# A change to a kernel

A Trainium2 kernel in Tile. Each change is traced through the code before it is run; then its result is given, and at the end why.

## The inputs

From the reference program:

~~~python
D_MODEL = 1024
BATCH = 1
SEQ = 1024
DEPTH = 1
EPS = 1e-6
CHUNK = 64
GLA_HEADS = 4
GLA_DK = 128
GLA_DV = 256
GLA_QK = GLA_HEADS * GLA_DK
GLA_V = GLA_HEADS * GLA_DV
GLA_GATE_RANK = 16
GLA_GATE_TEMP = 16.0
RET_HEADS = 4
RET_DK = 256
RET_DV = 512
RET_QK = RET_HEADS * RET_DK
RET_V = RET_HEADS * RET_DV
ROPE_BASE = 10000.0
IN_SPLITS = (GLA_QK, GLA_QK, GLA_V, GLA_V, GLA_GATE_RANK, RET_QK, RET_QK, RET_V, RET_V, D_MODEL, D_MODEL)
D_IN = sum(IN_SPLITS)
N_GROUPS = 4
EXPERTS_PER_GROUP = 8
N_EXPERTS = N_GROUPS * EXPERTS_PER_GROUP
TOP_K_IN_GROUP = 2
EXPERT_HIDDEN = 512
EXPERT_BLOCK = 128
kernel_name = "hybrid_gla_retnet_hmoe_block"
_drawn_inputs = setup_inputs
def setup_inputs(seed: int = 0) -> dict:
    key = jax.random.key(seed)
    ks = jax.random.split(key, 24)
    f32 = jnp.float32
    def nrm(k, shape, scale):
        return jax.random.normal(k, shape, f32) * scale
    x = jax.random.normal(ks[0], (BATCH, SEQ, D_MODEL), f32)
    offsets = jax.random.randint(ks[1], (BATCH, 1), 0, 512)
    positions = (jnp.arange(SEQ, dtype=jnp.int32)[None, :] + offsets).astype(jnp.int32)
    return {
        "x": x,
        "positions": positions,
        "norm_mix_w": 1.0 + nrm(ks[2], (DEPTH, D_MODEL), 0.02),
        "w_in": nrm(ks[3], (DEPTH, D_MODEL, D_IN), D_MODEL ** -0.5),
        "gla_gk_up": nrm(ks[4], (DEPTH, GLA_GATE_RANK, GLA_QK), GLA_GATE_RANK ** -0.5),
        "gla_gk_bias": nrm(ks[5], (DEPTH, GLA_QK), 0.1),
        "gla_norm_w": 1.0 + nrm(ks[6], (DEPTH, GLA_DV), 0.02),
        "w_branch_gla": nrm(ks[7], (DEPTH, GLA_V, D_MODEL), GLA_V ** -0.5),
        "ret_norm_w": 1.0 + nrm(ks[8], (DEPTH, RET_V), 0.02),
        "w_branch_ret": nrm(ks[9], (DEPTH, RET_V, D_MODEL), RET_V ** -0.5),
        "w_out": nrm(ks[10], (DEPTH, D_MODEL, D_MODEL), D_MODEL ** -0.5),
        "norm_ffn_w": 1.0 + nrm(ks[11], (DEPTH, D_MODEL), 0.02),
        "router_group_w": nrm(ks[12], (DEPTH, D_MODEL, N_GROUPS), D_MODEL ** -0.5),
        "router_group_b": nrm(ks[13], (DEPTH, N_GROUPS), 0.01),
        "router_expert_w": nrm(ks[14], (DEPTH, N_GROUPS, D_MODEL, EXPERTS_PER_GROUP), D_MODEL ** -0.5),
        "router_expert_b": nrm(ks[15], (DEPTH, N_GROUPS, EXPERTS_PER_GROUP), 0.01),
        "expert_w_gate": nrm(ks[16], (DEPTH, N_EXPERTS, D_MODEL, EXPERT_HIDDEN), D_MODEL ** -0.5),
        "expert_w_up": nrm(ks[17], (DEPTH, N_EXPERTS, D_MODEL, EXPERT_HIDDEN), D_MODEL ** -0.5),
        "expert_w_down": nrm(ks[18], (DEPTH, N_EXPERTS, EXPERT_HIDDEN, D_MODEL), EXPERT_HIDDEN ** -0.5),
        "norm_final_w": 1.0 + nrm(ks[19], (D_MODEL,), 0.02),
    }
def setup_inputs(seed=0):
    import zlib
    import numpy as np
    out = dict(_drawn_inputs(seed))
    spreads = {}
    factors = {'gla_norm_w': 11.023,
     'ret_norm_w': 13.012,
     'router_group_b': 20.84,
     'router_expert_b': 15.628,
     'norm_final_w': 8.027,
     'norm_ffn_w': 3.246}
    for name, (base, spread) in spreads.items():
        noise = np.random.default_rng([zlib.crc32(name.encode()), seed]).standard_normal(out[name].shape)
        drawn = base * np.exp(spread * noise) if base else spread * noise
        out[name] = __import__('jax').numpy.asarray(drawn.astype(out[name].dtype))
    for name, factor in factors.items():
        out[name] = (out[name] * factor).astype(out[name].dtype)
    return out
~~~

## The kernel

This version passes the check below. Parts that the changes do not touch are left out, as marked.

~~~python
import numpy as np
import concourse.bass as bass
import concourse.tile as tile
from concourse import mybir
from concourse.bass import ds
import concourse._compat as _compat
def _warn_once_fixed(msg, *args, **kwargs):
    kwargs.pop("level", None)
_compat.warn_once_per_call_stack = _warn_once_fixed
_compat.log.warn_once_per_call_stack = _warn_once_fixed
bass.log.warn_once_per_call_stack = _warn_once_fixed
F32 = mybir.dt.float32
F32R = mybir.dt.float32r
BF16 = mybir.dt.bfloat16
I32 = mybir.dt.int32
AF = mybir.ActivationFunctionType
OP = mybir.AluOpType
AX = mybir.AxisListType
EPS = 1e-6
D = 1024
SEQ = 1024
HALF = 512
NEXP = 32
OFF_GQ, OFF_GK, OFF_GV, OFF_GG, OFF_GD = 0, 512, 1024, 2048, 3072
OFF_RQ, OFF_RK, OFF_RV, OFF_RG = 3088, 4112, 5136, 7184
OFF_MA, OFF_MB = 9232, 10256
GUARD = -60.0
BIG = 3.0e38
NSLOT = 36
NRAW = 2
_COLS = {}
_W = 0
# ... lines 33 to 36 left out
CONST_W = _W
def _const_table():
    t = np.zeros((128, CONST_W), np.float32)
    def put(name, a):
        o, w = _COLS[name]
        t[:, o:o + w] = np.asarray(a, np.float64).reshape(128, w).astype(np.float32)
# ... lines 43 to 45 left out
    put("strict", p[:, None] < p[None, :])
    put("iota", np.broadcast_to(p[None, :], (128, 128)))
    put("reset", np.broadcast_to((np.arange(512) % 128 != 0)[None, :], (128, 512)))
    g = 1.0 - 2.0 ** (-5.0 - np.arange(4))
    i = p[:, None, None] + 128 * np.arange(4)[None, None, :]
# ... lines 51 to 54 left out
    t[:, _COLS["theta"][0]] = np.float32(1.0) / (10000.0 ** ramp.astype(np.float64)).astype(np.float32)
    put("desc", np.broadcast_to(8 - np.arange(8), (128, 8)))
    dest = p[:, None, None] + 128 * np.arange(8)[None, :, None] + 0 * np.arange(2)[None, None, :]
    put("desth", dest // 32)
    put("destl", dest % 32)
    return t
TWO_PI = (6.283203125, -1.7818063497543335e-05, 2.430840251310684e-10)
PI = float(np.float32(np.pi))
def hybrid_block(tc, a, out, dbg=None):
    nc = tc.nc
    ACT, DVE, PE, POOL, SP = nc.scalar, nc.vector, nc.tensor, nc.gpsimd, nc.sync
    w_in = a["w_in"][0].rearrange("(k p) n -> p k n", p=128)
    w_bg = a["w_branch_gla"][0].rearrange("(k p) n -> p k n", p=128)
    w_br = a["w_branch_ret"][0].rearrange("(k p) n -> p k n", p=128)
    w_out = a["w_out"][0].rearrange("(k p) n -> p k n", p=128)
    x_t = a["x"][0].rearrange("(t p) d -> p t d", p=128)
    out_t = out[0].rearrange("(t p) d -> p t d", p=128)
    u2_d = tc.dram_tile([SEQ, D], F32, name="u2_d")
    h_d = tc.dram_tile([SEQ, D], F32, name="h_d")
    st_d = tc.dram_tile([4, 128, 2, 512], F32, name="st_d")
    sm_d = [tc.dram_tile([128, 8, HALF], F32, name=f"sm{i}_d") for i in range(2)]
    ma_d = tc.dram_tile([128, 8, HALF], F32, name="ma_d")
    vt_d = tc.dram_tile([1024, HALF], F32, name="vt_d")
    of_d = tc.dram_tile([HALF, 1024], F32, name="of_d")
    sf_d = tc.dram_tile([128, 4, 256], F32, name="sf_d")
    ix_d = tc.dram_tile([2, 128, NEXP], I32, name="ix_d")
    import contextlib
    top = contextlib.ExitStack()
    consts = top.enter_context(tc.tile_pool(name="consts", bufs=1))
    psum = top.enter_context(tc.tile_pool(name="psum", bufs=8, space=bass.MemoryType.PSUM))
    wraw = top.enter_context(tc.tile_pool(name="wraw", bufs=2))
    wsp = top.enter_context(tc.tile_pool(name="wsp", bufs=2))
    small = top.enter_context(tc.tile_pool(name="small", bufs=2))
    def bank(shape=(128, 512), dt=F32):
        return psum.tile(list(shape), dt, name="bank", tag="bank")
    ct = consts.tile([128, CONST_W], F32, name="ct")
    SP.dma_start(ct, a["consts"])
    def C(name):
        o, w = _COLS[name]
        return ct[:, o:o + w]
    ident, mask = C("ident"), C("mask")
    gneg = C("gneg").rearrange("p (h t) -> p h t", h=4)
# ... lines 97 to 100 left out
    def column(name, src, n):
        t = consts.tile([128, n], F32, name=name)
        SP.dma_start(t, src.rearrange("(n p) -> p n", p=128), allow_small_descriptors=True) if False else \
            SP.dma_start(t, src.rearrange("(n p) -> p n", p=128))
        return t
    def spread(name, src, n):
        t = consts.tile([128, n], F32, name=name)
        SP.dma_start(t, bass.AP(tensor=src.tensor, offset=src.offset, ap=[[0, 128], [1, n]]))
        return t
    nmix = column("nmix", a["norm_mix_w"][0], 8)
    gnw = column("gnw", a["gla_norm_w"][0], 2)
# ... lines 112 to 114 left out
    gku = consts.tile([16, 512], F32, name="gku")
    SP.dma_start(gku, a["gla_gk_up"][0])
    wr = consts.tile([128, 8, 36], F32, name="wr")
    SP.dma_start(wr[:, :, 0:4], a["router_group_w"][0].rearrange("(k p) n -> p k n", p=128))
    for g in range(4):
        SP.dma_start(wr[:, :, 4 + 8 * g:12 + 8 * g], a["router_expert_w"][0, g].rearrange("(k p) n -> p k n", p=128))
    rb = consts.tile([128, 36], F32, name="rb")
    t_ = a["router_group_b"]
    SP.dma_start(rb[:, 0:4], bass.AP(tensor=t_.tensor, offset=t_.offset, ap=[[0, 128], [1, 4]]))
    t_ = a["router_expert_b"]
    SP.dma_start(rb[:, 4:36], bass.AP(tensor=t_.tensor, offset=t_.offset, ap=[[0, 128], [1, 32]]))
    strict_b = consts.tile([128, 128], BF16, name="strict_b")
    DVE.tensor_copy(strict_b, C("strict"))
    ones_b = consts.tile([128, 128], BF16, name="ones_b")
    DVE.memset(ones_b, 1.0)
    s_gla = consts.tile([128, 4, 256], F32, name="s_gla")
    E_all = consts.tile([128, 2, 8, 32], F32, name="E_all")
    rk_all = consts.tile([128, 8, 2], F32, name="rk_all")
    bv = consts.tile([128, 8, 2, 6, 32], BF16, name="bv")
    vals = consts.tile([128, 8, 2, 6], BF16, name="vals")
# ... lines 135 to 137 left out
    base = consts.tile([128, 32], F32, name="base")
    DVE.memset(base, 0.0)
    flag_i = consts.tile([1, 2], I32, name="flag_i")
    def rsqrt(dst, src, n):
        t = small.tile([128, 16], I32, name="rs_i", tag="rs_i")[:, :n]
        y = small.tile([128, 16], F32, name="rs_y", tag="rs_y")[:, :n]
        b = small.tile([128, 16], F32, name="rs_b", tag="rs_b")[:, :n]
        DVE.tensor_scalar(t, src.bitcast(I32), 1, None, op0=OP.logical_shift_right)
        DVE.tensor_scalar(y.bitcast(I32), t, -1, 0x5f3759df, op0=OP.mult, op1=OP.add)
        for i in range(3):
            DVE.tensor_mul(b, y, y)
            DVE.scalar_tensor_tensor(b, b, -0.5, src, op0=OP.mult, op1=OP.mult)
            DVE.scalar_tensor_tensor(dst if i == 2 else y, b, 1.5, y, op0=OP.add, op1=OP.mult)
    def split(hi, lo, src, scale=None):
        if scale is None:
            ACT.copy(hi, src)
            DVE.tensor_sub(lo, src, hi.bitcast(F32))
        else:
            ACT.activation(hi, src, AF.Copy, scale=scale)
            DVE.scalar_tensor_tensor(lo, src, scale, hi.bitcast(F32), op0=OP.mult, op1=OP.subtract)
    class Acc:
        def __init__(self, ps, n):
            self.ps, self.n, self.i = ps, n, 0
        def add(self, lh, ll, rh, rl):
            for l, r in ((lh, rh), (lh, rl), (ll, rh)):
                PE.matmul(self.ps, l, r, start=self.i == 0, stop=self.i == 3 * self.n - 1)
                self.i += 1
    def load_w(src, kt, n, swap=False):
        raw = wraw.tile([128, kt, n], F32, name="w_raw", tag="w_raw")
        SP.dma_start(raw, src)
        if swap:
            hi = wsp.tile([128, kt, 2, n // 2], F32R, name="w_hi", tag="w_hi")
            lo = wsp.tile([128, kt, 2, n // 2], F32R, name="w_lo", tag="w_lo")
            r = raw.rearrange("p k (i two) -> p k two i", two=2)
            for t in range(2):
                split(hi[:, :, t, :], lo[:, :, t, :], r[:, :, t, :])
            hi, lo = (z.rearrange("p k two i -> p k (two i)") for z in (hi, lo))
        else:
            hi = wsp.tile([128, kt, n], F32R, name="w_hi", tag="w_hi")
            lo = wsp.tile([128, kt, n], F32R, name="w_lo", tag="w_lo")
            h = kt // 2
            for s in (slice(0, h), slice(h, kt)):
                split(hi[:, s], lo[:, s], raw[:, s])
        return hi, lo
    ypool = top.enter_context(tc.tile_pool(name="ypool", bufs=8))
    mixers = contextlib.ExitStack()
    upool = mixers.enter_context(tc.tile_pool(name="upool", bufs=1))
    trig = mixers.enter_context(tc.tile_pool(name="trig", bufs=1))
    cur = [mixers.enter_context(tc.tile_pool(name="slots", bufs=NSLOT))]
    def slot(shape=(128, 512), dt=F32):
        return cur[0].tile(list(shape), dt, name="slot", tag="slot")
    def sq_sum(dst, src, cols):
        j = small.tile([128, 512], BF16, name="junk", tag="junk")[:, :cols]
        ACT.activation(j, src, AF.Square, accum_out=dst)
    def rms_rows(rows):
        s2 = small.tile([128, 4, 2], F32, name="s2")
        ss = small.tile([128, 16], F32, name="ss")
        rstd = small.tile([128, 16], F32, name="rstd")
        for t in range(4):
            for c in range(2):
                sq_sum(s2[:, t, c:c + 1], rows[t][c], 512)
        DVE.tensor_add(ss[:, :4], s2[:, :, 0], s2[:, :, 1])
        DVE.tensor_scalar(ss[:, :4], ss[:, :4], 1.0 / D, EPS, op0=OP.mult, op1=OP.add)
        rsqrt(rstd[:, :4], ss[:, :4], 4)
        return rstd
    class Half:
        def __init__(self, half):
            self.half, self.tok0 = half, HALF * half
            self.x = x_t[:, 4 * half:4 * half + 4, :]
        def load_x(self):
            self.xn = [[slot(), slot()] for t in range(4)]
            for t in range(4):
                for c in range(2):
                    SP.dma_start(self.xn[t][c], self.x[:, t, 512 * c:512 * c + 512])
        def norm_x(self):
            xn = self.xn
            rstd = rms_rows(xn)
            for t in range(4):
                for c in range(2):
                    DVE.tensor_scalar(xn[t][c], xn[t][c], rstd[:, t:t + 1], None, op0=OP.mult)
        def turn_x(self):
            self.uh, self.ul = [], []
            for k in range(8):
                ps = bank()
                for t in range(4):
                    PE.transpose(ps[:, 128 * t:128 * t + 128], self.xn[t][k // 4][:, 128 * (k % 4):128 * (k % 4) + 128], ident)
                hi = upool.tile([128, HALF], F32R, name=f"uh{k}")
                lo = upool.tile([128, HALF], F32R, name=f"ul{k}")
                split(hi, lo, ps, nmix[:, k:k + 1])
                self.uh.append(hi)
                self.ul.append(lo)
        def feat(self, w, c0):
            ps = bank()
            acc = Acc(ps, 8)
            for k in range(8):
                acc.add(w[0][:, k, c0:c0 + 128], w[1][:, k, c0:c0 + 128], self.uh[k], self.ul[k])
            return ps
        def toks(self, w, part, accs):
            if part == 0:
                accs[:] = [Acc(bank(), 8) for t in range(4)]
            for t in range(4):
                for k in range(4):
                    s = slice(128 * t, 128 * t + 128)
                    accs[t].add(self.uh[4 * part + k][:, s], self.ul[4 * part + k][:, s], w[0][:, k, :], w[1][:, k, :])
        def gate(self, w, i, c):
            for j in range(2):
                ps = self.feat(w, 128 * j)
                s = slot()
                ACT.activation(s, ps, AF.Sigmoid)
                SP.dma_start(sm_d[i][:, 2 * c + j, :], s)
        def decay_in(self, w):
            ps = self.feat(w, 0)
            self.gd = slot((16, 512))
            ACT.copy(self.gd, ps[0:16, :])
        def decays(self):
            self.la, self.ep, self.en = [], [], []
            mn = small.tile([128, 4], F32, name="mn")
            self.el = small.tile([128, 4, 4], F32, name="el")
            es = []
            for h in range(4):
                ps = bank()
                PE.matmul(ps, gku[:, 128 * h:128 * h + 128], self.gd, start=True, stop=True)
                l = slot()
                e = slot()
                DVE.tensor_scalar(l, ps, gkb[:, h:h + 1], 0.0, op0=OP.add, op1=OP.min)
                ACT.activation(e, ps, AF.Abs, bias=gkb[:, h:h + 1])
                self.la.append(l)
                es.append(e)
            for h in range(4):
                ACT.activation(es[h], es[h], AF.Exp, scale=-1.0)
                ACT.activation(es[h], es[h], AF.Ln, bias=1.0)
                DVE.tensor_sub(self.la[h], self.la[h], es[h])
                cum = es[h]
                DVE.tensor_tensor_scan(cum, C("reset"), self.la[h], 0.0, op0=OP.mult, op1=OP.add)
                DVE.tensor_reduce(mn[:, h:h + 1], cum.rearrange("p (c i) -> p c i", c=4)[:, :, 127], axis=AX.X, op=OP.min)
                p_, n_ = slot(), cum
                ACT.activation(p_, cum, AF.Exp, scale=1.0 / 16)
                ACT.activation(n_, cum, AF.Exp, scale=-1.0 / 16)
                DVE.tensor_copy(self.el[:, h, :], p_.rearrange("p (c i) -> p c i", c=4)[:, :, 127])
                self.ep.append(p_)
                self.en.append(n_)
            mn1 = small.tile([128, 1], F32, name="mn1")
            DVE.tensor_reduce(mn1, mn, axis=AX.X, op=OP.min)
            ps = bank()
            PE.transpose(ps[0:1, 0:128], mn1, ident)
            mn2 = small.tile([1, 2], F32, name="mn2")
            DVE.tensor_reduce(mn2[:, 0:1], ps[0:1, 0:128], axis=AX.X, op=OP.min)
            DVE.tensor_scalar(mn2[:, 1:2], mn2[:, 0:1], 16.0 * GUARD, None, op0=OP.is_lt)
            DVE.tensor_copy(flag_i[:, self.half:self.half + 1], mn2[:, 1:2])
        def gla_q(self, w, pair):
            self.qt = []
            for j in range(2):
                ps = self.feat(w, 128 * j)
                q = self.ep[2 * pair + j]
                DVE.scalar_tensor_tensor(q, ps, 128.0 ** -0.5, q, op0=OP.mult, op1=OP.mult)
                self.qt.append(q)
        def gla_k(self, w, pair):
            self.kt = []
            for j in range(2):
                ps = self.feat(w, 128 * j)
                k = self.en[2 * pair + j]
                DVE.tensor_mul(k, ps, k)
                self.kt.append(k)
        def gla_v(self, w, part):
            if part == 0:
                self.accs = []
            self.toks(w, part, self.accs)
            if part == 1:
                self.v = []
                for t in range(4):
                    s = slot((128, 2, 256))
                    ACT.copy(s.rearrange("p j d -> p (j d)"), self.accs[t].ps)
                    self.v.append(s)
        def gla_g(self, w, part, pair):
            if part == 0:
                self.accs = []
            self.toks(w, part, self.accs)
            if part == 1:
                self.gg = getattr(self, "gg", {})
                for t in range(4):
                    s = slot((128, 2, 256))
                    ACT.activation(s.rearrange("p j d -> p (j d)"), self.accs[t].ps, AF.Silu)
                    self.gg[pair, t] = s
        def gla_scores(self):
            self.sc, self.kk = [], []
            for j in range(2):
                q, k = self.qt[j], self.kt[j]
                ps = bank((128, 4, 128))
                for c in range(4):
                    PE.matmul(ps[:, c, :], k[:, 128 * c:128 * c + 128], q[:, 128 * c:128 * c + 128], start=True, stop=True)
                sc = slot((128, 4, 128))
                DVE.tensor_mul(sc, ps, mask[:, None, :].broadcast_to([128, 4, 128]))
                ps = bank((128, 4, 128))
                for c in range(4):
                    PE.transpose(ps[:, c, :], k[:, 128 * c:128 * c + 128], ident)
                kk = slot((128, 4, 128))
                ACT.copy(kk, ps)
                self.sc.append(sc)
                self.kk.append(kk)
        def gla_chunk(self, c, pair):
            half = self.half
            first = half == 0 and c == 0
            last = half == 1 and c == 3
            self.og = getattr(self, "og", {})
            po = bank((128, 2, 256))
            so = slot((128, 2, 256))
            self.og[pair, c] = so
            for j in range(2):
                h = 2 * pair + j
                vc = self.v[c][:, j, :]
                PE.matmul(po[:, j, :], self.sc[j][:, c, :], vc, start=True, stop=first)
                if not first:
                    PE.matmul(po[:, j, :], self.qt[j][:, 128 * c:128 * c + 128], s_gla[:, h, :], start=False, stop=True)
                if not last:
                    pu = bank((128, 256))
                    PE.matmul(pu, self.kk[j][:, c, :], vc, start=True, stop=True)
                    el = self.el[:, h, c:c + 1]
                    if first:
                        DVE.tensor_scalar(s_gla[:, h, :], pu, el, None, op0=OP.mult)
                    else:
                        tmp = small.tile([128, 256], F32, name="s_tmp", tag="s_tmp")
                        DVE.tensor_add(tmp, pu, s_gla[:, h, :])
                        DVE.tensor_scalar(s_gla[:, h, :], tmp, el, None, op0=OP.mult)
            ACT.copy(so, po)
        def gla_norm(self, pair):
            ss = small.tile([128, 16], F32, name="ss")[:, :8]
            rstd = small.tile([128, 16], F32, name="rstd")[:, :8]
            for t in range(4):
                for j in range(2):
                    sq_sum(ss[:, 2 * t + j:2 * t + j + 1], self.og[pair, t][:, j, :], 256)
            DVE.tensor_scalar(ss, ss, 1.0 / 256, EPS, op0=OP.mult, op1=OP.add)
            rsqrt(rstd, ss, 8)
            for t in range(4):
                for j in range(2):
                    o = self.og[pair, t][:, j, :]
                    DVE.scalar_tensor_tensor(o, o, rstd[:, 2 * t + j:2 * t + j + 1], self.gg[pair, t][:, j, :],
                                             op0=OP.mult, op1=OP.mult)
        def gla_turn(self, pair):
            if pair == 0:
                self.gh, self.gl = [], []
            for j in range(2):
                for f in range(2):
                    ps = bank()
                    for t in range(4):
                        PE.transpose(ps[:, 128 * t:128 * t + 128], self.og[pair, t][:, j, 128 * f:128 * f + 128], ident)
                    hi, lo = slot(dt=F32R), slot(dt=F32R)
                    split(hi, lo, ps, gnw[:, f:f + 1])
                    self.gh.append(hi)
                    self.gl.append(lo)
        def gla_y(self, w, c):
            for j in range(2):
                s = slot()
                SP.dma_start(s, sm_d[0][:, 2 * c + j, :])
                ps = bank()
                acc = Acc(ps, 8)
                for k in range(8):
                    acc.add(w[0][:, k, 128 * j:128 * j + 128], w[1][:, k, 128 * j:128 * j + 128], self.gh[k], self.gl[k])
                DVE.tensor_mul(s, s, ps)
                SP.dma_start(ma_d[:, 2 * c + j, :], s)
        def angles(self):
            pos_i = slot(dt=I32)
            src = a["positions"]
            SP.dma_start(pos_i, bass.AP(tensor=src.tensor, offset=src.offset + self.tok0, ap=[[0, 128], [1, HALF]]))
            ang, n_, nh, r, nl = slot(), slot(), slot(), slot(), slot()
            DVE.tensor_copy(n_, pos_i)
            DVE.tensor_scalar(ang, n_, C("theta"), None, op0=OP.mult)
            MG = 1.5 * 2.0 ** 23
            DVE.tensor_scalar(n_, ang, 1.0 / (2.0 * np.pi), MG, op0=OP.mult, op1=OP.add)
            DVE.tensor_scalar(n_, n_, MG, None, op0=OP.subtract)
            DVE.tensor_scalar(nh, n_, MG * 2048, None, op0=OP.add)
            DVE.tensor_scalar(nh, nh, MG * 2048, None, op0=OP.subtract)
            DVE.tensor_sub(nl, n_, nh)
            for i, c in enumerate(TWO_PI[:2]):
                DVE.scalar_tensor_tensor(r, nh, -c, ang if i == 0 else r, op0=OP.mult, op1=OP.add)
                DVE.scalar_tensor_tensor(r, nl, -c, r, op0=OP.mult, op1=OP.add)
            DVE.scalar_tensor_tensor(r, n_, -TWO_PI[2], r, op0=OP.mult, op1=OP.add)
            self.sin = trig.tile([128, HALF], F32, name="sin_t")
            self.cos = trig.tile([128, HALF], F32, name="cos_t")
            def wrap(z, tmp):
                DVE.tensor_scalar(tmp, z, PI, -2.0 * np.pi, op0=OP.is_gt, op1=OP.mult)
                DVE.tensor_add(z, z, tmp)
            wrap(r, ang)
            DVE.tensor_scalar(ang, r, -PI, 2.0 * np.pi, op0=OP.is_lt, op1=OP.mult)
            DVE.tensor_add(r, r, ang)
            DVE.tensor_scalar(r, r, PI, -PI, op0=OP.min, op1=OP.max)
# ... lines 423 to 427 left out
        def rotary(self, w):
            pe, po = self.feat(w, 0), self.feat(w, 128)
            res = []
            for p0, p1, op in ((pe, po, OP.subtract), (po, pe, OP.add)):
                t0, t1 = slot(), slot()
                DVE.tensor_mul(t0, p0, self.cos)
                DVE.tensor_mul(t1, p1, self.sin)
                DVE.tensor_tensor(t0, t0, t1, op=op)
                hi, lo = slot(dt=F32R), slot(dt=F32R)
                split(hi, lo, t0)
                res.append((t0, hi, lo))
            return res
        def ret_k(self, w):
            self.kr = self.rotary(w)
        def ret_q(self, w):
            self.qr = self.rotary(w)
        def ret_kturn(self):
            self.kh, self.kl = [], []
            for j2 in range(2):
                ps = bank((128, 2, 256))
                for j in range(2):
                    for two in range(2):
                        c0 = 128 * (2 * j2 + j)
                        PE.transpose(ps[:, j, 128 * two:128 * two + 128], self.kr[two][0][:, c0:c0 + 128], ident)
                hi, lo = slot((128, 2, 256), F32R), slot((128, 2, 256), F32R)
                split(hi, lo, ps)
                self.kh += [hi[:, 0], hi[:, 1]]
                self.kl += [lo[:, 0], lo[:, 1]]
        def ret_scores(self):
            self.ph, self.pl = [], []
            for j in range(4):
# ... lines 459 to 467 left out
                dg = small.tile([128, 128], F32, name="diag", tag="diag")
# ... lines 469 to 474 left out
        def ret_v(self, w, part, h):
            if part == 0:
                self.accs = []
            self.toks(w, part, self.accs)
            if part == 1:
                self.vh = [slot(dt=F32R) for _ in range(4)]
                self.vl = [slot(dt=F32R) for _ in range(4)]
                for t in range(4):
                    split(self.vh[t], self.vl[t], self.accs[t].ps, gneg[:, h, t:t + 1])
        def ret_g(self, w, part, h):
            if part == 0:
                self.accs = []
            self.toks(w, part, self.accs)
            if part == 1:
                self.sg = [slot() for _ in range(4)]
                for t in range(4):
                    ACT.activation(self.sg[t], self.accs[t].ps, AF.Silu)
# ... lines 492 to 512 left out
        def ret_hand(self):
            o = {k: getattr(self, k) for k in ("qr", "ph", "pl", "vh", "vl", "sg")}
            if self.half:
                o["sh"], o["sl"] = self.sh, self.sl
            self.o = o
        def ret_out(self, h):
            o = self.o
            mv = small.tile([128, 4, 2], F32, name="mv")
            for i in range(4):
# ... lines 522 to 531 left out
                bs = small.tile([128, 6], F32, name="bs", tag="bs")
# ... lines 533 to 535 left out
            rstd = small.tile([128, 16], F32, name="rstd")
            vv = small.tile([128, 16], F32, name="ss")
# ... lines 538 to 543 left out
        def ret_turn(self, h):
            sg = self.o["sg"]
            self.oh, self.ol = [], []
            for f in range(4):
                ps = bank()
                for t in range(4):
                    PE.transpose(ps[:, 128 * t:128 * t + 128], sg[t][:, 128 * f:128 * f + 128], ident)
                hi, lo = slot(dt=F32R), slot(dt=F32R)
                split(hi, lo, ps, rnw[:, 4 * h + f:4 * h + f + 1])
                self.oh.append(hi)
                self.ol.append(lo)
        def ret_y(self, w, h, c):
            if h == 0 and c == 0:
                self.yb = [ypool.tile([128, HALF], F32, name="yb", tag="yb") for f in range(8)]
# ... lines 558 to 568 left out
        def merge(self):
            self.mh, self.ml = [], []
            for f in range(8):
                s, m = slot(), slot()
                SP.dma_start(m, ma_d[:, f, :])
                SP.dma_start(s, sm_d[1][:, f, :])
                DVE.tensor_mul(s, s, self.yb[f])
                DVE.tensor_add(s, s, m)
                hi, lo = slot(dt=F32R), slot(dt=F32R)
                split(hi, lo, s)
                self.mh.append(hi)
                self.ml.append(lo)
        def load_h(self):
            self.ht = [[slot(), slot()] for t in range(4)]
            for c in range(2):
                for t in range(4):
                    SP.dma_start(self.ht[t][c], self.x[:, t, 512 * c:512 * c + 512])
        def project(self, w, c, part):
            if part == 0:
                self.accs_h = [Acc(bank(), 8) for t in range(4)]
            for t in range(4):
                s = slice(128 * t, 128 * t + 128)
                for k in range(4):
                    self.accs_h[t].add(self.mh[4 * part + k][:, s], self.ml[4 * part + k][:, s], w[0][:, k, :], w[1][:, k, :])
                if part == 1:
                    h = self.ht[t][c]
                    DVE.tensor_add(h, h, self.accs_h[t].ps)
                    SP.dma_start(h_d[self.tok0 + 128 * t:self.tok0 + 128 * t + 128, 512 * c:512 * c + 512], h)
        def turn_h(self, c):
            if c == 0:
                self.pl_ = bank((36, 512))
            for k in range(4 * c, 4 * c + 4):
                ps = bank()
                for t in range(4):
                    PE.transpose(ps[:, 128 * t:128 * t + 128], self.ht[t][c][:, 128 * (k % 4):128 * (k % 4) + 128], ident)
                s = slot()
                ACT.activation(s, ps, AF.Copy, scale=nffn[:, k:k + 1])
                PE.matmul(self.pl_, wr[:, k, :], s, start=k == 0, stop=k == 7)
        def router(self):
# ... lines 608 to 610 left out
            rsm = rt.enter_context(tc.tile_pool(name="rsm", bufs=1))
# ... lines 612 to 625 left out
            lg = rsm.tile([128, 4, 36], F32, name="lg")
            DVE.tensor_mul(lg, ps, rstd[:, 0:4, None].broadcast_to([128, 4, 36]))
            DVE.tensor_add(lg, lg, rb[:, None, :].broadcast_to([128, 4, 36]))
            def sm_(n, name):
                return rsm.tile([128, 4, n], F32, name=name)
            def col(t):
                return t[:, :, 0]
            def first_max(src, n, name):
                mx, d, km = sm_(1, name + "mx"), sm_(n, name + "d"), sm_(1, name + "km")
                e, oh = sm_(n, name + "e"), sm_(n, name + "oh")
                DVE.tensor_reduce(col(mx), src, axis=AX.X, op=OP.max)
                DVE.tensor_tensor(d, src, mx.broadcast_to([128, 4, n]), op=OP.subtract)
                DVE.tensor_scalar(e, d, 0.0, None, op0=OP.is_equal)
                DVE.tensor_mul(e, e, C("desc")[:, None, 0:n].broadcast_to([128, 4, n]))
                DVE.tensor_reduce(col(km), e, axis=AX.X, op=OP.max)
                DVE.tensor_tensor(oh, e, km.broadcast_to([128, 4, n]), op=OP.is_equal)
                return mx, d, oh
# ... lines 643 to 645 left out
            tmp = rsm.tile([128, 4, 4, 8], F32, name="etmp")
# ... lines 647 to 661 left out
            eb = rsm.tile([128, 4, 32], BF16, name="eb")
            DVE.tensor_add(eb, Ek[0], Ek[1])
            ps = bank((128, 2, 4, 32))
            PE.matmul(ps[:, 0], strict_b, eb, start=True, stop=True)
            PE.matmul(ps[:, 1], ones_b, eb, start=True, stop=True)
            DVE.tensor_reduce(col(gs), ge, axis=AX.X, op=OP.add)
            DVE.reciprocal(gi, gs)
            DVE.tensor_scalar(den, dd, 1.0, None, op0=OP.add)
            DVE.reciprocal(den, den)
            wt = rsm.tile([128, 4, 2], F32, name="wt")
            DVE.tensor_mul(wt[:, :, 0:1], gi, den)
            DVE.tensor_mul(wt[:, :, 1:2], wt[:, :, 0:1], dd)
            pt = vals[:, 4 * half:4 * half + 4]
            for i in range(3):
                DVE.tensor_copy(pt[:, :, :, i], wt)
# ... lines 677 to 679 left out
            for t in range(4):
                DVE.tensor_add(rk[:, t, :], ps[:, 0, t, :], base)
                DVE.tensor_add(base, base, ps[:, 1, t, :])
            for kk in range(2):
                tm = sm_(32, "rkt")
                DVE.tensor_mul(tm, rk, Ek[kk])
                DVE.tensor_reduce(rk_all[:, 4 * half:4 * half + 4, kk], tm, axis=AX.X, op=OP.add)
                for i in range(6):
                    src = vals[:, 4 * half:4 * half + 4, kk, i:i + 1]
                    DVE.tensor_mul(bv[:, 4 * half:4 * half + 4, kk, i, :], Ek[kk], src.broadcast_to([128, 4, 32]))
            rt.close()
    H = [Half(0), Half(1)]
    prog = []
    def add(fn, *args, spec=None):
        prog.append((spec, fn, args))
    def s256(off, swap=False):
        return (w_in[:, :, off:off + 256], 8, 256, swap)
    def s512(w, off, part):
        return (w[:, 4 * part:4 * part + 4, off:off + 512], 4, 512, False)
    def seq(z):
        d = {}
        def put(name, fn, *args, spec=None):
            d.setdefault(name, []).append((spec, fn, args))
        put("x", z.load_x)
        put("norm", z.norm_x)
        put("turn", z.turn_x)
        put("dec", z.decay_in, spec=(w_in[:, :, OFF_GD:OFF_GD + 128], 8, 128, False))
        put("decays", z.decays)
        for i, off in enumerate((OFF_MA, OFF_MB)):
            for c in range(4):
                put(f"gate{4 * i + c}", z.gate, i, c, spec=s256(off + 256 * c))
        for p in range(2):
            put(f"gq{p}", z.gla_q, p, spec=s256(OFF_GQ + 256 * p))
            put(f"gk{p}", z.gla_k, p, spec=s256(OFF_GK + 256 * p))
            for part in range(2):
                put(f"gv{p}", z.gla_v, part, spec=s512(w_in, OFF_GV + 512 * p, part))
                put(f"gg{p}", z.gla_g, part, p, spec=s512(w_in, OFF_GG + 512 * p, part))
            put(f"gs{p}", z.gla_scores)
            for c in range(4):
                put(f"gc{p}{c}", z.gla_chunk, c, p)
        for p in range(2):
            put(f"gn{p}", z.gla_norm, p)
            put(f"gt{p}", z.gla_turn, p)
        for c in range(4):
            put(f"gy{c}", z.gla_y, c, spec=(w_bg[:, :, 256 * c:256 * c + 256], 8, 256, False))
        put("ang", z.angles)
        for h in range(4):
            put(f"rk{h}", z.ret_k, spec=s256(OFF_RK + 256 * h, True))
            put(f"rq{h}", z.ret_q, spec=s256(OFF_RQ + 256 * h, True))
            for part in range(2):
                put(f"rv{h}{part}", z.ret_v, part, h, spec=s512(w_in, OFF_RV + 512 * h, part))
                put(f"rg{h}{part}", z.ret_g, part, h, spec=s512(w_in, OFF_RG + 512 * h, part))
            put(f"rkt{h}", z.ret_kturn)
            put(f"rs{h}", z.ret_scores)
            put(f"rst{h}", z.ret_state, h)
            put(f"rst{h}", z.ret_hand)
            put(f"ro{h}", z.ret_out, h)
            put(f"rt{h}", z.ret_turn, h)
            for c in range(2):
                put(f"ry{h}{c}", z.ret_y, h, c, spec=(w_br[:, 4 * h:4 * h + 4, 512 * c:512 * c + 512], 4, 512, False))
        put("merge", z.merge)
        put("lh", z.load_h)
        for c in range(2):
            for part in range(2):
                put(f"wo{c}{part}", z.project, c, part, spec=s512(w_out, 512 * c, part))
            put(f"th{c}", z.turn_h, c)
        put("route", z.router)
        return d
    S = [seq(z) for z in H]
    def do(half, *names):
        for n in names:
            prog.extend(S[half][n])
    def middle(half):
        do(half, "gq0", "gk0", "gv0", "gs0", "gc00", "gg0", "gc01", "gc02", "gc03", "gn0", "gq1", "gk1", "gt0", "gv1", "gs1",
           "gc10", "gg1", "gc11", "gc12", "gc13", "gn1", "rk0", "gt1", "gy0", "gy1", "gy2", "gy3", "rq0")
        if half == 0:
            do(half, "rv00", "rkt0", "rv01", "rs0", "rg00", "rg01", "rst0")
        else:
            do(half, "rv00", "rv01", "rs0", "rg00", "rg01", "rst0")
        for h in range(1, 4):
            p = h - 1
            do(half, f"rk{h}", f"ro{p}", f"rq{h}", f"rt{p}", f"rv{h}0", f"rv{h}1", f"ry{p}0", f"ry{p}1")
            if half == 0:
                do(half, f"rkt{h}")
            do(half, f"rs{h}", f"rg{h}0", f"rg{h}1", f"rst{h}")
    do(0, "x", "norm", "turn", "dec", "gate0", "decays", "gate1", "gate2", "gate3", "ang", "gate4", "gate5", "gate6", "gate7")
    middle(0)
    do(1, "x", "norm")
    do(0, "ro3")
    do(1, "turn")
    do(0, "rt3")
    do(1, "dec", "gate0")
    do(0, "ry30", "ry31", "merge", "lh")
    do(1, "gate1")
    do(0, "wo00", "wo01", "th0")
    do(1, "gate2")
    do(0, "wo10", "wo11", "th1")
    do(1, "gate3", "gate4")
    do(0, "route")
    do(1, "decays", "gate5", "ang", "gate6", "gate7")
    middle(1)
    do(1, "ro3", "rt3", "ry30", "ry31")
    n_mix = len(prog)
    do(1, "merge", "lh", "wo00", "wo01", "th0", "wo10", "wo11", "th1", "route")
    slabs = [i for i, (spec, _, _) in enumerate(prog) if spec]
    ready = {}
    ahead = 0
    for i, (spec, fn, args) in enumerate(prog):
        if i == n_mix:
            mixers.close()
            late = contextlib.ExitStack()
            mraw = top.enter_context(tc.tile_pool(name="mraw", bufs=5))
            mk = top.enter_context(tc.tile_pool(name="mk", bufs=1))
            cur[0] = late.enter_context(tc.tile_pool(name="slots2", bufs=26))
        nxt = [j for j in slabs if j >= i][:2 if spec else 1]
        for j in nxt:
            if j not in ready:
                ready[j] = load_w(*prog[j][0])
        if spec:
            fn(ready.pop(i), *args)
        else:
            fn(*args)
    late.close()
    moe = contextlib.ExitStack()
    mp = moe.enter_context(tc.tile_pool(name="mp", bufs=2))
    mraw2 = moe.enter_context(tc.tile_pool(name="mraw2", bufs=NRAW))
    def slot_lists(gix, swt):
        ps = bank((128, 6, 32))
        for t in range(8):
            for kk in range(2):
                av = mp.tile([128, 128], BF16, name="av")
                DVE.tensor_scalar(av, C("iota"), rk_all[:, t, kk:kk + 1], None, op0=OP.is_equal)
                i = 2 * t + kk
                PE.matmul(ps, av, bv[:, t, kk], start=i == 0, stop=i == 15)
        d0 = mp.tile([128, 32], F32, name="d0")
        DVE.tensor_scalar(d0, ps[:, 5, :], -4096.0, 4096.0, op0=OP.mult, op1=OP.add)
        DVE.scalar_tensor_tensor(d0, ps[:, 3, :], 32.0, d0, op0=OP.mult, op1=OP.add)
        DVE.tensor_add(gix, ps[:, 4, :], d0)
        DVE.tensor_copy(d0, ps[:, 2, :])
        DVE.tensor_add(d0, ps[:, 1, :], d0)
        DVE.tensor_add(swt, ps[:, 0, :], d0)
    count = [0]
    def raw_tile(shape):
        i = count[0] % (7 + NRAW)
        count[0] += 1
        if i < 2:
            return wraw.tile(shape, F32, name="m_raw", tag="w_raw")
        return (mraw if i < 7 else mraw2).tile(shape, F32, name="m_raw", tag="m_raw")
    def dsplit(raw):
        shape = list(raw.shape)
        hi = wsp.tile(shape, F32R, name="m_hi", tag="w_hi")
        lo = wsp.tile(shape, F32R, name="m_lo", tag="w_lo")
        n = shape[1] // 2
        for s in (slice(0, n), slice(n, 2 * n)):
            split(hi[:, s], lo[:, s], raw[:, s])
        return hi, lo
    def expert(wg, wu, wd, xg, gi, wt):
        POOL.indirect_dma_start(out=xg, out_offset=None, in_=u2_d[:, :],
                                in_offset=bass.IndirectOffsetOnAxis(ap=gi, axis=0),
                                bounds_check=SEQ - 1, oob_is_err=False)
        xh = mp.tile([128, 8, 128], F32R, name="xh")
        xl = mp.tile([128, 8, 128], F32R, name="xl")
        xs = xg.rearrange("t (f k) -> t k f", k=8)
        for g in range(2):
            ps = bank((128, 4, 128))
            for k in range(4):
                PE.transpose(ps[:, k, :], xs[:, 4 * g + k, :], ident)
            split(xh[:, 4 * g:4 * g + 4], xl[:, 4 * g:4 * g + 4], ps)
        accs = [Acc(bank(), 8), Acc(bank(), 8)]
        for g in range(2):
            for w, acc in zip((wg, wu), accs):
                raw = raw_tile([128, 4, 512])
                SP.dma_start(raw, w.rearrange("(p k) n -> p k n", k=8)[:, 4 * g:4 * g + 4, :])
                hi, lo = dsplit(raw)
                for k in range(4):
                    acc.add(xh[:, 4 * g + k, :], xl[:, 4 * g + k, :], hi[:, k, :], lo[:, k, :])
        sl_ = mp.tile([128, 512], F32, name="sl")
        ACT.activation(sl_, accs[0].ps, AF.Silu)
        DVE.tensor_mul(sl_, sl_, accs[1].ps)
        ps = bank((128, 4, 128))
        hs = sl_.rearrange("t (f k) -> t k f", k=4)
        for k in range(4):
            PE.transpose(ps[:, k, :], hs[:, k, :], ident)
        hh = mp.tile([128, 4, 128], F32R, name="hh")
        hl = mp.tile([128, 4, 128], F32R, name="hl")
        split(hh, hl, ps)
        accs = [Acc(bank(), 4), Acc(bank(), 4)]
        for g in range(2):
            raw = raw_tile([128, 2, 1024])
            SP.dma_start(raw, wd.rearrange("(p k) n -> p k n", k=4)[:, 2 * g:2 * g + 2, :])
            hi, lo = dsplit(raw)
            for n in range(2):
                for k in range(2):
                    s = slice(512 * n, 512 * n + 512)
                    accs[n].add(hh[:, 2 * g + k, :], hl[:, 2 * g + k, :], hi[:, k, s], lo[:, k, s])
        ys = mp.tile([128, D], F32, name="ys")
        for n in range(2):
            ACT.activation(ys[:, 512 * n:512 * n + 512], accs[n].ps, AF.Copy, scale=wt)
        POOL.indirect_dma_start(out=h_d[:, :], out_offset=bass.IndirectOffsetOnAxis(ap=gi, axis=0), in_=ys,
                                in_offset=None, bounds_check=SEQ - 1, oob_is_err=False, compute_op=OP.add)
    count = [0]
    xgs = []
    for i in range(3):
        t = mk.tile([128, D], F32, name=f"xg{i}")
        POOL.memset(t, 0.0)
        xgs.append(t)
    gix = mk.tile([128, 32], I32, name="gix")
    swt = mk.tile([128, 32], F32, name="swt")
    slot_lists(gix, swt)
    for e in range(NEXP):
        expert(a["expert_w_gate"][0, e], a["expert_w_up"][0, e], a["expert_w_down"][0, e], xgs[e % 3],
               gix[:, e:e + 1], swt[:, e:e + 1])
    fw = mk.tile([128, D], F32, name="fw")
    src = a["norm_final_w"]
    SP.dma_start(fw, bass.AP(tensor=src.tensor, offset=src.offset, ap=[[0, 128], [1, D]]))
    for t in range(8):
        z = raw_tile([128, D])
        SP.dma_start(z, h_d[128 * t:128 * t + 128, :])
        ss = small.tile([128, 16], F32, name="ss")
        rstd = small.tile([128, 16], F32, name="rstd")
        s2 = small.tile([128, 4, 2], F32, name="s2")
        for c in range(2):
            sq_sum(s2[:, 0, c:c + 1], z[:, 512 * c:512 * c + 512], 512)
        DVE.tensor_add(ss[:, 0:1], s2[:, 0, 0:1], s2[:, 0, 1:2])
        DVE.tensor_scalar(ss[:, 0:1], ss[:, 0:1], 1.0 / D, EPS, op0=OP.mult, op1=OP.add)
        rsqrt(rstd[:, 0:1], ss[:, 0:1], 1)
        DVE.scalar_tensor_tensor(z, z, rstd[:, 0:1], fw, op0=OP.mult, op1=OP.mult)
        SP.dma_start(out_t[:, t, :], z)
    moe.close()
    top.close()
_INS = ["x", "positions", "norm_mix_w", "w_in", "gla_gk_up", "gla_gk_bias", "gla_norm_w", "w_branch_gla", "ret_norm_w",
        "w_branch_ret", "w_out", "norm_ffn_w", "router_group_w", "router_group_b", "router_expert_w", "router_expert_b",
        "expert_w_gate", "expert_w_up", "expert_w_down", "norm_final_w"]
def kernel(**inputs):
    import concourse.bacc as bacc
    from concourse.bass_utils import run_bass_kernel_spmd
    nc = bacc.Bacc("TRN2", target_bir_lowering=False, num_devices=1)
    arrays, a = {}, {}
    for name in _INS + ["consts"]:
        v = _const_table() if name == "consts" else np.ascontiguousarray(inputs[name])
        arrays[f"in_{name}_dram"] = v
        a[name] = nc.dram_tensor(f"in_{name}_dram", v.shape, mybir.dt.from_np(v.dtype), kind="ExternalInput").ap()
    out = nc.dram_tensor("out_0_dram", (1, SEQ, D), F32, kind="ExternalOutput").ap()
    with tile.TileContext(nc) as tc:
        hybrid_block(tc, a, out)
    r = run_bass_kernel_spmd(nc, [arrays], core_ids=[0])
    return r.results[0]["out_0_dram"]
~~~

## The check

Each version is built for the chip and then run in the instruction-level simulator with its race detector on. The run must end, and the outputs must be finite and agree with the reference within bounds. A version can fail by a data race, a semaphore race, a deadlock, NaN or inf, wrong values, a read of memory that it has not written, or a refusal by the build. The simulator fills memory that was never written with NaN and refuses most reads of bytes that still belong to an earlier tile. Tile gives a tile its slot at its first write; tiles of one tag take their slots in the order in which the code first writes them, while other ready work may be reordered; a deadlock over slots is found when the kernel is built.

## Change 1, to the kernel above

~~~diff
--- before.py
+++ after.py
@@ -76,8 +76,10 @@
     ma_d = tc.dram_tile([128, 8, HALF], F32, name="ma_d")
     vt_d = tc.dram_tile([1024, HALF], F32, name="vt_d")
     of_d = tc.dram_tile([HALF, 1024], F32, name="of_d")
-    sf_d = tc.dram_tile([128, 4, 256], F32, name="sf_d")
-    ix_d = tc.dram_tile([2, 128, NEXP], I32, name="ix_d")
+    sf_d = [tc.dram_tile([128, 4, 256], F32, name=f"sf{i}_d") for i in range(2)]
+    la_d = tc.dram_tile([128, 4, HALF], F32, name="la_d")
+    ix_d = tc.dram_tile([128, NEXP], I32, name="ix_d")
+    iw_d = tc.dram_tile([128, NEXP], F32, name="iw_d")
     import contextlib
     top = contextlib.ExitStack()
     consts = top.enter_context(tc.tile_pool(name="consts", bufs=1))
@@ -267,6 +269,7 @@
                 ACT.activation(es[h], es[h], AF.Exp, scale=-1.0)
                 ACT.activation(es[h], es[h], AF.Ln, bias=1.0)
                 DVE.tensor_sub(self.la[h], self.la[h], es[h])
+                SP.dma_start(la_d[:, h, :], self.la[h])
                 cum = es[h]
                 DVE.tensor_tensor_scan(cum, C("reset"), self.la[h], 0.0, op0=OP.mult, op1=OP.add)
                 DVE.tensor_reduce(mn[:, h:h + 1], cum.rearrange("p (c i) -> p c i", c=4)[:, :, 127], axis=AX.X, op=OP.min)
@@ -359,6 +362,53 @@
                         DVE.tensor_add(tmp, pu, s_gla[:, h, :])
                         DVE.tensor_scalar(s_gla[:, h, :], tmp, el, None, op0=OP.mult)
             ACT.copy(so, po)
+        def gla_exact(self):
+            half = self.half
+            flag = nc.values_load(flag_i[0:1, half:half + 1], min_val=0, max_val=1)
+            with tc.If(flag > 0):
+                ones = small.tile([128, 1], F32, name="ones_f")
+                DVE.memset(ones, 1.0)
+                for h in range(4):
+                    q, k, al = slot(), slot(), slot()
+                    ps = self.feat(load_w(w_in[:, :, OFF_GQ + 128 * h:OFF_GQ + 128 * h + 128], 8, 128), 0)
+                    ACT.mul(q, ps, 128.0 ** -0.5)
+                    ps = self.feat(load_w(w_in[:, :, OFF_GK + 128 * h:OFF_GK + 128 * h + 128], 8, 128), 0)
+                    ACT.copy(k, ps)
+                    SP.dma_start(al, la_d[:, h, :])
+                    ACT.activation(al, al, AF.Exp, scale=1.0 / 16)
+                    w = load_w(w_in[:, :, OFF_GV + 256 * h:OFF_GV + 256 * h + 256], 8, 256)
+                    for j in range(2):
+                        ps = self.feat(w, 128 * j)
+                        v = slot()
+                        ACT.copy(v, ps)
+                        SP.dma_start(vt_d[256 * h + 128 * j:256 * h + 128 * j + 128, :], v)
+                    n = 8
+                    with tc.For_i(0, 256, n) as i:
+                        s0 = small.tile([128, n], F32, name="s0")
+                        if half:
+                            SP.dma_start(s0, sf_d[0][:, h, ds(i, n)])
+                        else:
+                            DVE.memset(s0, 0.0)
+                        s1 = small.tile([128, n], F32, name="s1")
+                        ps = bank((128, 4, n))
+                        for u in range(n):
+                            vb, kv = slot(), slot()
+                            SP.dma_start(vb, vt_d[ds(i + (256 * h + u), 1), :].broadcast_to([128, HALF]))
+                            DVE.tensor_mul(kv, k, vb)
+                            DVE.tensor_tensor_scan(vb, al, kv, s0[:, u:u + 1], op0=OP.mult, op1=OP.add)
+                            DVE.tensor_copy(s1[:, u:u + 1], vb[:, HALF - 1:HALF])
+                            DVE.tensor_mul(kv, vb, q)
+                            for t in range(4):
+                                PE.matmul(ps[:, t, u:u + 1], kv[:, 128 * t:128 * t + 128], ones, start=True, stop=True)
+                        ob = small.tile([128, 4, n], F32, name="ob")
+                        ACT.copy(ob, ps)
+                        SP.dma_start(of_d.rearrange("(t p) d -> p t d", p=128)[:, :, ds(i + 256 * h, n)], ob)
+                        SP.dma_start(sf_d[1][:, h, ds(i, n)], s1)
+                for (pair, t), o in self.og.items():
+                    SP.dma_start(o.rearrange("p j d -> p (j d)"), of_d[128 * t:128 * t + 128, 512 * pair:512 * pair + 512])
+                SP.dma_start(s_gla, sf_d[1])
+            if half == 0:
+                SP.dma_start(sf_d[0], s_gla)
         def gla_norm(self, pair):
             ss = small.tile([128, 16], F32, name="ss")[:, :8]
             rstd = small.tile([128, 16], F32, name="rstd")[:, :8]
@@ -717,6 +767,7 @@
             put(f"gs{p}", z.gla_scores)
             for c in range(4):
                 put(f"gc{p}{c}", z.gla_chunk, c, p)
+        put("gx", z.gla_exact)
         for p in range(2):
             put(f"gn{p}", z.gla_norm, p)
             put(f"gt{p}", z.gla_turn, p)
@@ -750,8 +801,8 @@
         for n in names:
             prog.extend(S[half][n])
     def middle(half):
-        do(half, "gq0", "gk0", "gv0", "gs0", "gc00", "gg0", "gc01", "gc02", "gc03", "gn0", "gq1", "gk1", "gt0", "gv1", "gs1",
-           "gc10", "gg1", "gc11", "gc12", "gc13", "gn1", "rk0", "gt1", "gy0", "gy1", "gy2", "gy3", "rq0")
+        do(half, "gq0", "gk0", "gv0", "gs0", "gc00", "gg0", "gc01", "gc02", "gc03", "gq1", "gk1", "gv1", "gs1",
+           "gc10", "gg1", "gc11", "gc12", "gc13", "gx", "gn0", "gn1", "rk0", "gt0", "gt1", "gy0", "gy1", "gy2", "gy3", "rq0")
         if half == 0:
             do(half, "rv00", "rkt0", "rv01", "rs0", "rg00", "rg01", "rst0")
         else:
@@ -889,6 +940,35 @@
     for e in range(NEXP):
         expert(a["expert_w_gate"][0, e], a["expert_w_up"][0, e], a["expert_w_down"][0, e], xgs[e % 3],
                gix[:, e:e + 1], swt[:, e:e + 1])
+    cf = mp.tile([1, 32], F32, name="cf")
+    ci = mk.tile([1, 32], I32, name="ci")
+    nb_f = mp.tile([1, 1], F32, name="nb_f")
+    nb_i = mk.tile([1, 1], I32, name="nb_i")
+    DVE.tensor_copy(cf, base[0:1, :])
+    DVE.tensor_reduce(nb_f, cf, axis=AX.X, op=OP.max)
+    DVE.tensor_scalar(nb_f, nb_f, -1.0, None, op0=OP.add)
+    DVE.tensor_copy(nb_i, nb_f)
+    DVE.tensor_scalar(nb_i, nb_i, 7, None, op0=OP.arith_shift_right)
+    nb = nc.values_load(nb_i[0:1, 0:1], min_val=0, max_val=7)
+    with tc.If(nb > 0):
+        with tc.For_i(0, nb, 1):
+            DVE.tensor_scalar(rk_all, rk_all, -128.0, None, op0=OP.add)
+            DVE.tensor_scalar(base, base, -128.0, None, op0=OP.add)
+            DVE.tensor_scalar(cf, base[0:1, :], 0.0, None, op0=OP.max)
+            DVE.tensor_copy(ci, cf)
+            slot_lists(gix, swt)
+            SP.dma_start(ix_d, gix)
+            SP.dma_start(iw_d, swt)
+            with tc.For_i(0, NEXP, 1) as e:
+                left = nc.values_load(ci[0:1, ds(e, 1)], min_val=0, max_val=SEQ)
+                with tc.If(left > 0):
+                    gi = mp.tile([128, 1], I32, name="gi")
+                    wi = mp.tile([128, 1], F32, name="wi")
+                    SP.dma_start(gi, ix_d[:, ds(e, 1)])
+                    SP.dma_start(wi, iw_d[:, ds(e, 1)])
+                    expert(a["expert_w_gate"][0, ds(e, 1)].rearrange("o k n -> (o k) n"),
+                           a["expert_w_up"][0, ds(e, 1)].rearrange("o k n -> (o k) n"),
+                           a["expert_w_down"][0, ds(e, 1)].rearrange("o k n -> (o k) n"), xgs[0], gi, wi)
     fw = mk.tile([128, D], F32, name="fw")
     src = a["norm_final_w"]
     SP.dma_start(fw, bass.AP(tensor=src.tensor, offset=src.offset, ap=[[0, 128], [1, D]]))
~~~

### Trace

1. The diff, hunk by hunk.
- Hunk 1: `sf_d` becomes two DRAM tiles [128,4,256]; new `la_d` [128,4,512] and `iw_d` [128,32]; `ix_d` becomes [128,32].
- Hunk 2: `decays` stores each `self.la[h]` (tag `slot`) to `la_d[:, h, :]`.
- Hunk 3: new `gla_exact`: a load of `flag_i`, a `tc.If` holding `load_w` calls (tags `w_raw`, `w_hi`, `w_lo`), `slot` and `bank` tiles, a `For_i` over 256 by 8, writes to `vt_d`, `of_d`, `sf_d[1]`, `og`, `s_gla`; after it, a store to `sf_d[0]`.
- Hunk 4: registers `"gx"`, without `spec`.
- Hunk 5: `gn0` and `gt0` move behind pair 1; `gx` precedes `gn0`.
- Hunk 6: an overflow loop after the 32 experts: `cf`, `ci`, `nb_f`, `nb_i`, nested `If` and `For_i`, `slot_lists` and `expert` again.

2. Hunks 1 and 2. Does the store race with a later write? `la[h]` is final after `tensor_sub`, and afterwards only the scan reads it. Half 1 rewrites `la_d` after half 0's `gx` in program order, and Tile tracks that tile's accesses. `ix_d` and `iw_d` are stored before the inner loop loads from them.

3. Which branches run? The flag needs `cum < 16 * -60 = -960`. The sum runs over 128 log-sigmoids of values near unit scale, about -0.8 each, so roughly -100 to -200. The flag is 0 in both halves. For `nb`: 2048 assignments over 32 experts average 64, with router biases of 0.21 and 0.16. The passing code handles ranks 0..127 only, so counts stay at or below 128, and `(128-1) >> 7 = 0`. Both bodies are skipped at run time, yet both are traced and given slots at build time.

4. Weight slots outside the `If`. The driver prefetches: `nxt = [j for j in slabs if j >= i][:2 if spec else 1]`. At `gg1` part 1, which has a spec, `nxt` holds itself and the next slab. After it come `gc11`, `gc12`, `gc13`, `gx`, `gn0`, `gn1`, none with a spec, so the next slab is `rk0`. Its `hi` and `lo` are written before `gx` and read in `ret_k`, after `gx`. With `wsp` at `bufs=2`, one of two `w_hi` slots and one of two `w_lo` slots stay held across the block. Could this be a cycle? The answer depends on how many pairs the block needs at once.

5. Weight slots inside the `If`, trip h=0. The q load writes `w_hi` tile A, read by 16 of the 24 matmuls of `feat`. The k load B needs a slot: the one free slot returns when A's matmuls finish, and those depend only on A, `uh`, `ul` and a bank. The v load C follows B, read by two `feat` calls. For h=1..3 the chain repeats. One slot suffices when slots come from a free pool, since no two of these pairs must be alive together. The sizes are 8×128×4 = 4 KiB and 8×256×4 = 8 KiB, within the existing 8 KiB slot. `w_raw` tiles are released once split, `rk0`'s included. The question of step 4 closes on this count; the margin is exactly one slot.

6. The `slot` tag, `NSLOT = 36`, half 0. Pair 0's `og` (4) and `gg` (4) now live until `gn0` and `gt0`. At `gc10`: ep of pair 1 (2), `v` 4, `sc`/`kk` 4, pair 0's 8, one `og`: 19. `gg1` adds 4 and `gc11`..`gc13` add 3, at most 26. At `gx`, 16 are held (`og` 8, `gg` 8). The block adds q, k, al (3), a transient v, and in the loop vb and kv per u. If all 16 of a trip were held, the total is 16+3+16 = 35, still within 36. After `gn1`, 8 `og` remain; `rk0` keeps 6 with 2 transient; `gt0` adds 8 and frees 4; `gt1` adds 8: peak 6+4+16 = 26. Half 1's counts are no higher; `la` of `decays` is released early. What `angles` holds in its omitted lines is not counted.

7. Stale `og` entries? `og` belongs to each `Half`, and all 8 keys are written by `ACT.copy(so, po)` before `gx`. `gla_norm` now runs after the conditional overwrite, on raw values in both cases. `gla_turn` keeps pair order 0, 1, so `gh[k]` matches `w_bg` rows. `self.el` lives through `gc13` as before. With the branch skipped the arithmetic is unchanged.

8. `SP.dma_start(sf_d[0], s_gla)` is a new access that does run. All four heads of `s_gla` were written: h=0,1 in `gc00` by the `first` path, h=2,3 in `gc10`. Half 1's `gc00` writes `s_gla` later, a write after read that Tile tracks on the tile. No unwritten bytes are read.

9. Operand legality inside `gla_exact`. The scan has `al`, `kv` and `s0[:, u:u+1]` in SBUF, all from partition 0. The matmul is fp32 `kv` [128,128] against `ones` [128,1], into one column of a bank of 4×8×4 = 128 bytes; each has `start=True, stop=True`, so cleared bits lose no sum. `ACT.copy(ob, ps)` follows all 32 writes. Indices: i=0,h=0 reads row 0 of `vt_d`; i=248,h=3,u=7 reads row 1023 of 1024. `of_d` columns end at 248+768+8 = 1024. The broadcast is on the DMA source, which the Trainium skill, DMA: Bandwidth & Descriptors, allows to repeat. All DMAs keep their dtype. PSUM: one or two banks live in the block, none held across it.

10. Space. New `small` tags at two buffers: `ones_f`, `s0`, `s1` (32 bytes at most) and `ob` (128 bytes), a few hundred bytes. New `mp` and `mk` tiles are 128 bytes or less. The total cannot be formed because `CONST_W` is left out.

11. Hunk 6. `base` is memset, then summed in the router, so `cf` reads written data. `nb_i` is an I32 tile shifted in place, as I32 to I32. Inside, `count[0]` stands at 32×6 = 192; six raw tiles take indices 3..8 of 9, from `mraw` and `mraw2`, each released after its split. `expert` holds at most two accumulators plus a transpose bank. `gi` loads one element per partition at a register offset; the Trainium skill notes that such a DMA lowers to a descriptor per element, 128 here. `rk_all`, `gix`, `swt` are rewritten only in the skipped body. The final norm reads `h_d` after the block.

12. Deciding lines of `_const_table`, `angles`, `ret_*` and `router` are partly left out and are not guessed at.

13. Weighing. No fault is certain. The tightest place is the `w_hi`/`w_lo` pair held for `rk0` across the `If`, closed by each `load_w` result being consumed by `self.feat` before the next one is needed. Second is a build refusal over dynamic slices or nested loops, which the printed lines do not show. The riskiest executed access is the `sf_d[0]` store, closed by the `first` writes to `s_gla`. The forecast is a pass.

Verdict before the run: it passes the check (chance of passing: 62 in 100).

### Result

The version deadlocked.

~~~text
DeadlockException: Deadlock detected!
Tile w_hi_1865 (needed by I-1857, BassTileConditionalBlock from kernel.py::368) is waiting for a slot of tag 'w_hi' (without tag= or offset=, a tile's tag is its name) of pool 'wsp' (bufs=2); only 1 of that tag's slots is held (by w_hi_1730), but this control-flow block can't start until as many are free as its body uses.
If the tiles on a line above must be live at the same time, raise bufs= for their tag or give some of them another tag.
  line 1003, in kernel: with tile.TileContext(nc) as tc:
~~~

## Trying a fix

Step 4 of the trace found the held pair; it is `w_hi_1730`, most likely the slab for `rk0`. Step 5 dismissed it by counting one live slot, but I-1857 starts only when both of the 2 `wsp` slots its body uses for `w_hi` are free. The prefetch must stop before `gla_exact`.

~~~diff
--- before.py
+++ after.py
@@ -836,4 +836,5 @@
     ready = {}
     ahead = 0
+    walls = [i for i, (spec, fn, args) in enumerate(prog) if fn in (H[0].gla_exact, H[1].gla_exact)]
     for i, (spec, fn, args) in enumerate(prog):
         if i == n_mix:
@@ -843,5 +844,6 @@
             mk = top.enter_context(tc.tile_pool(name="mk", bufs=1))
             cur[0] = late.enter_context(tc.tile_pool(name="slots2", bufs=26))
-        nxt = [j for j in slabs if j >= i][:2 if spec else 1]
+        wall = min([j for j in walls if j >= i], default=len(prog))
+        nxt = [j for j in slabs if i <= j < wall][:2 if spec else 1]
         for j in nxt:
             if j not in ready:
~~~

With `wall` at the next `gla_exact`, neither `gg1`, `gc11` to `gc13` nor `gx` loads `rk0`; it is loaded at `gn0`, so no `w_hi` or `w_lo` is held across the block in either half. Each slab step still loads itself. The main risk is a hidden second wait: 16 `slot` tiles of `og` and `gg` stay held out of 36, and the body may claim more than the 20 left. Chance of passing: 57 in 100.

The patched version deadlocked.

~~~text
DeadlockException: Deadlock detected!
Tile slot_1852 (needed by I-1849, BassTileConditionalBlock from kernel.py::368) is waiting for a slot of tag 'slot' (without tag= or offset=, a tile's tag is its name) of pool 'slots' (bufs=36); only 16 of that tag's slots are held (by slot_1200, slot_1326, slot_1328, slot_1330, slot_1332, slot_1335, slot_1352, slot_1369, slot_1658, slot_1776, slot_1778, slot_1780, slot_1782, slot_1785, slot_1802, slot_1819), but this control-flow block can't start until as many are free as its body uses.
If the tiles on a line above must be live at the same time, raise bufs= for their tag or give some of them another tag.
  line 1005, in kernel: with tile.TileContext(nc) as tc:
~~~

### A second try, on top of the first

The first fault is gone: the message no longer names `w_hi`, and a second wait that it hid now shows. `slot_1852` of block I-1849 waits in `slots` (bufs=36), where 16 are held: the 8 `og` and 8 `gg` slots counted in step 6, which gives 20 free. Tile demands the body's whole use before it starts. The code creates per head q, k, al (3), `v` (2) and `vb`, `kv` for 8 values of `u` (16): 21, over four heads 84. Even one head exceeds 20. The new `gla_exact` set this off. The `og` tiles must stay live and more bufs cost space, so the body must create fewer tiles. Four shared ones outside the head loop and one `vb`, `kv` pair per `For_i` make 4 + 8 = 12.

~~~diff
--- before.py
+++ after.py
@@ -369,6 +369,6 @@
                 ones = small.tile([128, 1], F32, name="ones_f")
                 DVE.memset(ones, 1.0)
+                q, k, al, v = slot(), slot(), slot(), slot()
                 for h in range(4):
-                    q, k, al = slot(), slot(), slot()
                     ps = self.feat(load_w(w_in[:, :, OFF_GQ + 128 * h:OFF_GQ + 128 * h + 128], 8, 128), 0)
                     ACT.mul(q, ps, 128.0 ** -0.5)
@@ -380,5 +380,4 @@
                     for j in range(2):
                         ps = self.feat(w, 128 * j)
-                        v = slot()
                         ACT.copy(v, ps)
                         SP.dma_start(vt_d[256 * h + 128 * j:256 * h + 128 * j + 128, :], v)
@@ -392,6 +391,6 @@
                         s1 = small.tile([128, n], F32, name="s1")
                         ps = bank((128, 4, n))
+                        vb, kv = slot(), slot()
                         for u in range(n):
-                            vb, kv = slot(), slot()
                             SP.dma_start(vb, vt_d[ds(i + (256 * h + u), 1), :].broadcast_to([128, HALF]))
                             DVE.tensor_mul(kv, k, vb)
~~~

All `slot` tiles of the body now number 12, and 16 + 12 = 28 fits 36 even if none is returned inside the block. The reused tiles are rewritten only after their reads, which Tile tracks, and the arithmetic stays the same. No space is added. What remains is a third fault behind this one, in the other tags, the dynamic slices or the overflow block of nested loops; the small slot count makes a pass more likely than not. Chance of passing: 77 in 100.

The patched version passed the check.

The run confirms that both waits are gone; the branch bodies likely did not run, and nothing ran on a chip. The patch cures the fault for the check. It gives up the prefetch of `rk0` across `gla_exact`, and in the body the buffering over `u` and heads. "the body must create fewer tiles" is too strict: its 12 `load_w` calls pass on 2 `w_hi` slots, so creation alone is no bar. A separate tag with no slot held across the block would also meet the rule, at the price of its space.

## Why change 1 failed

The messages state the deciding rule: a control-flow block cannot start until as many slots of a tag are free as its body uses. A slot that a tile keeps from before the block until after it is therefore lost to the body, and where the body needs it the two wait for each other. The kernel before the change had the same prefetch and also held `slot` tiles there, but no conditional block asked for slots.

The same rule decides `slot`. There the block writes the 8 `og` tiles, and `gn0` and `gn1` read all 16 held tiles after it; the patch leaves them held and shrinks the body's use.

On a chip. The build stops while the instructions are being ordered, so no program exists and nothing reaches a chip.

The trace in hindsight. Step 5 assumed that a tile inside a `tc.If` takes a slot as straight-line code does: "One slot suffices when slots come from a free pool". That closed step 4's question on unknown builder behaviour. Step 13 named this as the tightest place, wrongly held it closed because each `load_w` result is consumed before the next is needed, and forecast a pass.

Step 6 rests on the same assumption with "35, still within 36", a count of what is live in one trip rather than of what the whole body may claim. The second run refuted it.

The second fault of step 13, a refusal over dynamic slices or nested loops, is absent: the patched version keeps those lines and builds.

To carry over. When a change adds a `tc.If` whose body allocates from an existing tag, list the tiles of that tag written before the block and used in it or after it, prefetched ones included. Compare the free slots with what the whole body may claim, not with its peak of live tiles, even if the branch is skipped at run time. The 12 `load_w` calls that pass on 2 `w_hi` slots show that a body which creates more tiles than `bufs` can still start when all slots of the tag are free.
